# A change to a kernel

A Trainium2 kernel in raw Bass. Each change is traced through the code before it is run; then its result is given, and at the end why.

## The inputs

From the reference program:

~~~python
D_MODEL = 1024
BATCH = 1
SEQ = 512
DEPTH = 1
GLA_HEADS = 4
GLA_DK = 128
GLA_DV = 128
GLA_RANK = 16
GLA_TAU = 16.0
GLA_CHUNK = 64
CONV_CH = D_MODEL // 2
CONV_K = 3
SWA_Q_HEADS = 8
SWA_KV_HEADS = 2
SWA_HEAD_DIM = 64
SWA_WINDOW = 128
D_FF = 2816
FFN_CONV_K = 3
N_BRANCH = 3
EPS = 1e-6
MIX_SIZES = (
    GLA_HEADS * GLA_DK,
    GLA_HEADS * GLA_DK,
    GLA_HEADS * GLA_DV,
    GLA_HEADS * GLA_DV,
    GLA_RANK,
    CONV_CH,
    CONV_CH,
    CONV_CH,
    SWA_Q_HEADS * SWA_HEAD_DIM,
    SWA_KV_HEADS * SWA_HEAD_DIM,
    SWA_KV_HEADS * SWA_HEAD_DIM,
    N_BRANCH * D_MODEL,
)
D_IN_TOTAL = sum(MIX_SIZES)
N_META = 16
D_MIX = 2 * D_MODEL
HG_WIDTH = D_MIX // 2
HG_DK = 128
HG_HEADS = HG_WIDTH // 128
HG_DV = HG_WIDTH // HG_HEADS
HG_KEY = HG_HEADS * HG_DK
HG_CHUNK = 16
M2_WIDTH = D_MIX - HG_WIDTH
M2_HEADDIM = 64
M2_HEADS = M2_WIDTH // M2_HEADDIM
M2_STATE = 128
M2_GROUPS = 2
M2_HPG = M2_HEADS // M2_GROUPS
M2_GN = M2_GROUPS * M2_STATE
M2_CONV = 4
def setup_inputs(seed=0):
    out = dict(first_inputs(seed))
    for name, value in second_inputs(seed + 1).items():
        if name != "x":
            out[name + "_2"] = value
    return out
def setup_inputs(seed=0):
    import zlib
    import numpy as np
    out = dict(_drawn_inputs(seed))
    spreads = {}
    factors = {'gla_b_alpha': 8.0,
     'gla_norm_g': 7.108,
     'swa_sinks': 8.0,
     'g_ffn': 3.373,
     'hg_lb_logits_2': 8.0,
     'hg_norm_w_2': 3.248,
     'm2_conv_b_2': 3.42,
     'm2_d_2': 2.761,
     'ffn_conv_b_2': 4.798}
    for name, (base, spread) in spreads.items():
        noise = np.random.default_rng([zlib.crc32(name.encode()), seed]).standard_normal(out[name].shape)
        drawn = base * np.exp(spread * noise) if base else spread * noise
        out[name] = jnp.asarray(drawn.astype(out[name].dtype))
    for name, factor in factors.items():
        out[name] = (out[name] * factor).astype(out[name].dtype)
    return out
~~~

## The kernel

This version passes the check below. Parts that the changes do not touch are left out, as marked.

~~~python
from contextlib import ExitStack
import numpy as np
import concourse.bass as bass
from concourse import mybir
ALU = mybir.AluOpType
ACT = mybir.ActivationFunctionType
AXX = mybir.AxisListType.X
F32 = mybir.dt.float32
F32R = mybir.dt.float32r
I32 = mybir.dt.int32
P = 128
D = 1024
KD = D // P
SEQ = 512
META = 16
T2 = META + SEQ
BLK = 128
NBLK = SEQ // BLK
BANK = 512
EPS = 1e-6
GLA_H, GLA_C, GLA_RANK, GLA_TAU = 4, 64, 16, 16.0
SWA_G, SWA_T, SWA_HD, SWA_W = 2, 4, 64, 128
CONV_T = 4
FF = 2816
FT = FF // P
HG_H, HG_C, HG_S = 8, 32, 16
M2_T, M2_H, M2_G, M2_P = 8, 16, 2, 64
SUB = BLK // HG_C
USED = META - 4
UNIT = 128
PER = 8
RAW = 3
SPL = 3
AHEAD = SPL - 1
def plan():
    groups = []
    def full(kind, n, matrix, col, op="u", k=KD, k0=0):
        groups.append((kind, n, [(matrix, k0 + i, col, op, i) for i in range(k)]))
# ... lines 39 to 91 left out
NG = len(GROUPS)
FIRST_UNIT = [0]
for _g in GROUPS:
    FIRST_UNIT.append(FIRST_UNIT[-1] + len(_g[2]))
UNITS = [u for g in GROUPS for u in g[2]]
SLABS = -(-len(UNITS) // PER)
GROUP_OF = {(k, i): n for n, (k, i, _) in enumerate(GROUPS)}
ENDS = sorted({FIRST_UNIT[g + 1] - 1 for g in range(NG)}
              | {min(PER * (s + 1), len(UNITS)) - 1 for s in range(SLABS)})
END_NO = {u: n + 1 for n, u in enumerate(ENDS)}
def group_end(g):
    return END_NO[FIRST_UNIT[g + 1] - 1]
def slab_end(s):
    return END_NO[min(PER * (s + 1), len(UNITS)) - 1]
SLOTS1, SLOTS2 = 3, 2
def slot_of(g):
    return g % SLOTS1 if g < FIRST2 else SLOTS1 + (g - FIRST2) % SLOTS2
TURN = []
# ... lines 110 to 114 left out
def columns(g):
    kind = GROUPS[g][0]
    if g < FIRST2 or kind == "down2":
        return META, T2
    return (USED, T2) if kind in ("oh", "om", "up2") else (0, T2)
def base_of(g):
    n = columns(g)[1] - columns(g)[0]
    if g < FIRST2:
        return slot_of(g) * BANK
    first = 2 * BANK * (slot_of(g) - SLOTS1)
    return first if n <= BANK else first + BANK - n // 2
def halves(n):
    return [(0, n)] if n <= BANK else [(0, n // 2), (n // 2, n)]
SSM_SUM = 6 * BANK - T2 // 2
PCOL, NPAR = {}, 0
# ... lines 130 to 136 left out
    after = {g: [] for g in range(NG)}
    def put(kind, idx, *what):
        after[GROUP_OF[(kind, idx)]].extend(what)
# ... lines 140 to 155 left out
        after[g].sort(key=lambda s: s[0] == "prep")
# ... lines 157 to 187 left out
STEPS = schedule()
NORMS = ["g_mix", "g_ffn", "norm1", "norm2", "final"]
TILE_NO = {}
# ... lines 191 to 203 left out
BOTH = ("gr", "hg", "hf", "hq", "up", "up2", "mx", "mb", "mc", "mz")
PART_NO = {g: n + 1 for n, g in enumerate(g for g in range(NG) if GROUPS[g][0] in BOTH)}
def m2_channel(kind, i):
    return i + {"mx": 0, "mb": M2_T, "mc": M2_T + M2_G}[kind]
def norm_columns(which):
    return {"norm2": (USED, T2)}.get(which, (META, T2))
def program(nc, weights, xT, metaT, params, consts, cmask, w_alpha, outT):
    with ExitStack() as ctx:
        def sb(name, shape, dt=F32, scope=ctx):
            return scope.enter_context(nc.sbuf_tensor(name, shape, dt))
        def sem(name):
            return ctx.enter_context(nc.semaphore(name))
        ps = ctx.enter_context(nc.psum_tensor("ps", [P, 8, BANK], F32))
# ... lines 217 to 235 left out
        def pc(name, i=0, rows=P):
            return par[0:rows, PCOL[name] + i:PCOL[name] + i + 1]
        def carve(arena):
            at = [0]
            def take(*shape, at_=None):
                n = int(np.prod(shape))
                a = at[0] if at_ is None else at_
                at[0] = max(at[0], a + n)
                v = arena[:, a:a + n]
                if len(shape) == 2:
                    v = v.rearrange("p (a b) -> p a b", b=shape[1])
                if len(shape) == 3:
                    v = v.rearrange("p (a b c) -> p a b c", b=shape[1], c=shape[2])
                return v
# ... lines 250 to 271 left out
        take, at = carve(arena1[:, :])
# ... lines 273 to 295 left out
        take, at = carve(arena2[:, :])
# ... lines 297 to 300 left out
        KC = take(NBLK, (SUB + 1) * BLK)
# ... lines 302 to 315 left out
        cv = take(2, T2, at_=8 * T2)
        m_cols = take(2, NBLK, M2_H, at_=10 * T2)
        m_colm = take(2, M2_H, at_=10 * T2 + 2 * NBLK * M2_H)
        m_a = take(1, at_=10 * T2 + 2 * NBLK * M2_H + 2 * M2_H)
        m_al = take(2, NBLK, at_=10 * T2 + 2 * NBLK * M2_H + 2 * M2_H + 8)
        m_dte = take(2, NBLK, at_=10 * T2 + 2 * NBLK * M2_H + 2 * M2_H + 24)
        m_dec = take(2, NBLK, at_=10 * T2 + 2 * NBLK * M2_H + 2 * M2_H + 32)
        m_dtm = take(2, at_=10 * T2 + 2 * NBLK * M2_H + 2 * M2_H + 40)
        o2 = 12 * T2
        m_y = take(M2_T, T2, at_=o2)
        o2 += M2_T * T2
        m_bt = take(2, NBLK, P, at_=o2)
        m_btm = take(2, P, at_=o2 + 8 * P)
        m_cb = take(2, NBLK, BLK, at_=o2 + 10 * P)
        m_cbm = take(2, META, at_=o2 + 18 * P)
        o2 += 18 * P + 2 * META
        m_x = take(2, T2, at_=o2)
        o2 += 2 * T2
        m_er = take(2, T2, at_=o2)
        o2 += 2 * T2
        m_at = take(2, NBLK, BLK, at_=o2)
        m_atm = take(2, META, at_=o2 + 8 * BLK)
        o2 += 8 * BLK + 2 * META
        m_xt = take(3, NBLK, P, at_=o2)
        m_xtm = take(3, P, at_=o2 + 12 * P)
        o2 += 15 * P
        m_st = take(NBLK, P, at_=11 * T2)
        assert max(o2, hg_end) <= N3, (o2, hg_end, N3)
        par_in, meta_in, alpha_in = sem("par_in"), sem("meta_in"), sem("alpha_in")
        x_in = [sem(f"x_in{i}") for i in range(KD // 2)]
        w_in = [sem(f"w_in{i}") for i in range(RAW)]
        w_hi_ok, w_lo_ok, unit_end = sem("w_hi_ok"), sem("w_lo_ok"), sem("unit_end")
        acc_free = [sem(f"acc_free{i}") for i in range(SLOTS1 + SLOTS2)]
        dve_chain, act_chain, zeroed = sem("dve_chain"), sem("act_chain"), sem("zeroed")
        sq_ok, sq_added, sum_ok, rstd_ok = sem("sq_ok"), sem("sq_added"), sem("sum_ok"), sem("rstd_ok")
        sq2_ok, sq2_added, meta_sq, meta_sum = sem("sq2_ok"), sem("sq2_added"), sem("meta_sq"), sem("meta_sum")
        first_rstd, scaled_sum = sem("first_rstd"), sem("scaled_sum")
        u_full, u_hi_ok, u_lo_ok = sem("u_full"), sem("u_hi_ok"), sem("u_lo_ok")
        out_ok, out_done = sem("out_ok"), sem("out_done")
        tile_lo = sem("tile_lo")
        act_part, silu_ok, f_ok = sem("act_part"), sem("silu_ok"), sem("f_ok")
        negb_ok, lbd_ok, lbe_ok, lb_ok = sem("negb_ok"), sem("lbd_ok"), sem("lbe_ok"), sem("lb_ok")
        pa_ok, sp_ok, cum_ok, exp_ok, ready = (sem(x) for x in ("pa_ok", "sp_ok", "cum_ok", "exp_ok", "ready"))
        st_a, st_b, st_c, st_d = sem("st_a"), sem("st_b"), sem("st_c"), sem("st_d")
        attn_ok, tok_ok, state_ok, o_ok, r_ok = (sem(x) for x in ("attn_ok", "tok_ok", "state_ok", "o_ok", "r_ok"))
        sw_s, sw_m, sw_e, sw_p, sw_t, sw_pt, sw_o = (sem(f"swa_{x}") for x in
                                                     ("scores", "max", "exp", "prob", "turned", "probT", "out"))
        sv_t, sv_ok, sw_hi, sw_lo = sem("sv_turned"), sem("sv_ok"), sem("swa_hi"), sem("swa_lo")
        ssm_sem = {x: sem("ssm_" + x) for x in
                   ("a0", "dt", "cum", "turned", "cols", "bct", "bt", "cb", "x", "A", "row", "diff", "exp", "alast",
                    "dte", "xt", "attn", "ce", "B", "state", "C", "y", "sq", "sum", "r", "n")}
        block = ctx.enter_context(nc.Block())
        def acc(g, rows=P):
            c0, c1 = columns(g)
            return pf[0:rows, base_of(g):base_of(g) + c1 - c0]
        def product_done(eng, g):
            eng.wait_ge(unit_end, group_end(g))
        def evacuated(eng, g):
            eng.wait_ge(acc_free[slot_of(g)], TURN[g] + 1)
        def sums(which):
            c0, c1 = norm_columns(which)
            first = 7 * BANK if c1 - c0 <= BANK else 7 * BANK - (c1 - c0) // 2
            return first, c1 - c0
        def residual_ready(eng, which, k):
            if which == "g_mix":
                eng.wait_ge(x_in[k // 2], 16)
            else:
                evacuated(eng, GROUP_OF[({"g_ffn": "wo", "norm1": "down", "norm2": "om", "final": "down2"}[which], k)])
        def main(v):
            return v[:, META:T2].rearrange("p (b t) -> p b t", t=BLK)
        @block.sync
        def _(sp):
# ... lines 388 to 391 left out
            for s in range(SLABS):
                if s >= RAW:
                    sp.wait_ge(w_lo_ok, s - RAW + 1)
                n = min(PER, len(UNITS) - PER * s) * UNIT
                sp.dma_start(w_raw[:, s % RAW, 0:n], weights[s, :, 0:n]).then_inc(w_in[s % RAW], 16)
                if s == 0:
# ... lines 398 to 407 left out
        def _(pool):
            for s in range(SLABS):
                n = min(PER, len(UNITS) - PER * s) * UNIT
                pool.wait_ge(w_hi_ok, s + 1)
                nc.gpsimd.tensor_tensor(w_lo[:, s % SPL, 0:n], w_raw[:, s % RAW, 0:n], w_hi[:, s % SPL, 0:n],
                                        ALU.subtract).then_inc(w_lo_ok, 1)
        @block.tensor
        def _(pe):
            def mm(out, lhsT, rhs, start=True, stop=True):
                return nc.tensor.matmul(out, lhsT, rhs, start=start, stop=stop)
            def turn(out, x):
                k = x.shape[0]
                return nc.tensor.transpose(out, x, ident[0:k, 0:k])
# ... lines 421 to 463 left out
            def norm(which):
                first, n = sums(which)
                pe.wait_ge(zeroed, 1)
                pe.wait_ge(sq_added, (KD - 1) * (NORMS.index(which) + 1))
                for a, b in halves(n):
                    last = mm(pf[:, first + a:first + b], ones[:, :], r_bc[:, a:b])
                if which == "norm1":
                    pe.wait_ge(meta_sum, 1)
                    mm(ps[:, 5, 0:META], ones[:, :], ffn[:, 4, 0:META])
                    pe.wait_ge(sq2_added, KD - 1)
                    last = mm(ps[:, 6, :], ones[:, :], ffn[:, 0, :])
                last.then_inc(sum_ok, 1)
            def prep(n):
                if n < GLA_H:
                    if n == 0:
                        evacuated(pe, GROUP_OF[("ga", 0)])
                        pe.wait_ge(alpha_in, 16)
                    else:
                        pe.wait_ge(sp_ok, n)
                    mm(ps[:, 7, :], wal[0:GLA_RANK, n * P:(n + 1) * P], ga_sb[0:GLA_RANK, :]).then_inc(pa_ok, 1)
# ... lines 484 to 514 left out
            def head_b(n):
                gla = n < GLA_H
                kt, vt = (g_ktok, g_vtok) if gla else (h_ktok, h_vtok)
                pe.wait_ge(tok_ok, n + 1)
                pe.wait_ge(attn_ok, n + 1)
                if not gla:
                    mm(ps[:, 7, 272:400], h_ktm[0:META, :], h_vtm[0:META, :])
                for b in range(NBLK - 1):
                    last = mm(ps[:, 4, b * BLK:(b + 1) * BLK], kt[:, b, :], vt[:, b, :])
                last.then_inc(st_b, 1)
# ... lines 525 to 537 left out
            def head_d(n):
                gla = n < GLA_H
                pe.wait_ge(o_ok, n + 1)
                last = mm(ps[:, 6, :], ones[:, :], g_osq if gla else h_osq[:, META:T2])
                if not gla:
                    last = mm(ps[:, 7, 416:432], ones[:, :], h_osq[:, 0:META])
                last.then_inc(st_d, 1)
            def swa_v():
                evacuated(pe, GROUP_OF[("sv", 0)])
                for b in range(NBLK):
                    last = turn(ps[:, 4, b * P:(b + 1) * P], s_vf[:, b * P:(b + 1) * P])
                last.then_inc(sv_t, 1)
# ... lines 550 to 564 left out
            def swa_b(n):
                b = n // SWA_G
                pe.wait_ge(sw_p, n + 1)
                if n:
                    pe.wait_ge(sw_pt, n)
                for t in range(SWA_T):
                    for j in range(1 if b == 0 else 0, 2):
                        col = 6 * BANK + 256 * t + BLK * j
                        last = turn(pf[:, col:col + BLK], s_P[:, t, j * BLK:(j + 1) * BLK])
                last.then_inc(sw_t, 1)
            def swa_c(n):
                b, g = n // SWA_G, n % SWA_G
                lo = slice(SWA_HD * g, SWA_HD * (g + 1))
                pe.wait_ge(sw_pt, n + 1)
                if n:
                    pe.wait_ge(sw_lo, n)
                for t in range(SWA_T):
                    js = range(1 if b == 0 else 0, 2)
                    for j in js:
                        last = mm(ps[lo, 3, t * BLK:(t + 1) * BLK], s_vtok[:, b - 1 + j, lo], s_PT[:, t, j, :],
                                  start=(j == js[0]), stop=(j == 1))
                last.then_inc(sw_o, 1)
            S = ssm_sem
            def ssm_dt():
                pe.wait_ge(S["cum"], 1)
                pe.wait_ge(r_ok, GLA_H + HG_H)
                for i, v in enumerate((ac_t, dt_t)):
                    for b in range(NBLK):
                        turn(ps[:, 7, 64 * i + 16 * b:64 * i + 16 * b + 16],
                             v[0:M2_H, META + b * BLK:META + (b + 1) * BLK])
                    last = turn(ps[0:META, 7, 128 + 16 * i:144 + 16 * i], v[0:M2_H, 0:META])
                last.then_inc(S["turned"], 1)
            def ssm_bc(g):
                pe.wait_ge(S["x"], 2 * M2_G if g else 2 * M2_G)
                pe.wait_ge(S["cols"], 1)
                if g:
                    pe.wait_ge(S["bt"], g)
                    pe.wait_ge(S["cb"], g)
                for b in range(NBLK):
                    cols = slice(META + b * BLK, META + (b + 1) * BLK)
                    turn(ps[:, 4, b * P:(b + 1) * P], m_bc[:, g, cols])
                    mm(ps[:, 5, b * P:(b + 1) * P], m_bc[:, g, cols], m_bc[:, 2 + g, cols])
                turn(ps[0:META, 7, 0:128], m_bc[:, g, 0:META])
                mm(ps[0:META, 7, 128:144], m_bc[:, g, 0:META], m_bc[:, 2 + g, 0:META]).then_inc(S["bct"], 1)
            def ssm_a(t):
# ... lines 610 to 613 left out
                else:
                    pe.wait_ge(S["y"], t)
                    pe.wait_ge(S["state"], t)
                for i in range(2):
                    pick = ident[0:M2_H, 2 * t + i:2 * t + i + 1].broadcast_to((M2_H, P))
# ... lines 619 to 623 left out
            def ssm_b(t):
                g = t // 4
                pe.wait_ge(S["xt"], t + 1)
                mm(ps[:, 7, 160:288], m_btm[0:META, g, :], m_xtm[0:META, 2, :])
                for b in range(NBLK - 1):
                    last = mm(ps[:, 6, b * P:(b + 1) * P], m_bt[:, g, b, :], m_xt[:, 2, b, :])
                last.then_inc(S["B"], 1)
            def ssm_c(t):
                pe.wait_ge(S["state"], t + 1)
                pe.wait_ge(S["attn"], t + 1)
                for i in range(2):
                    rows = slice(M2_P * i, M2_P * (i + 1))
                    for b in range(NBLK):
                        out = ps[rows, 4, b * P:(b + 1) * P]
                        mm(out, m_xt[:, 1, b, rows], m_at[:, i, b, :], stop=False)
                        mm(out, m_st[:, b, rows], m_er[:, i, META + b * BLK:META + (b + 1) * BLK], start=False)
                    last = mm(ps[rows, 7, 288:304], m_xtm[0:META, 1, rows], m_atm[0:META, i, :])
                last.then_inc(S["C"], 1)
            def ssm_sum(t):
                pe.wait_ge(S["sq"], t + 1)
                if t == 0:
                    pe.wait_ge(S["state"], M2_T)
                if t == 4:
                    pe.wait_ge(S["r"], 1)
                for a, b in halves(T2):
                    last = mm(pf[:, SSM_SUM + a:SSM_SUM + b], ones[:, :], cv[:, t % 2, a:b],
                              start=(t % 4 == 0), stop=(t % 4 == 3))
                last.then_inc(S["sum"], 1)
            stages = {"norm": norm, "group": group, "prep": prep, "head_a": head_a, "head_b": head_b,
                      "head_c": head_c, "head_d": head_d, "swa_v": lambda _: swa_v(), "swa_a": swa_a,
# ... lines 654 to 659 left out
        def _(act):
            chain = [0]
            table = [None]
            def f(out, in_, func, **k):
                if func in (ACT.Tanh, ACT.Sigmoid, ACT.Silu):
                    table[0] = func
                return nc.scalar.activation(out, in_, func, **k)
            def exp_ln():
                if table[0] != "exp_ln":
                    nc.scalar.preload_act_table_set("natural_log_exp_and_others")
                    table[0] = "exp_ln"
            def link(ins):
                chain[0] += 1
                ins.then_inc(act_chain, 1)
                act.wait_ge(act_chain, chain[0])
            split = [0]
            def split_weights(g):
                until = min(SLABS, (FIRST_UNIT[g + 1] - 1) // PER + AHEAD + 1)
                for s in range(split[0], until):
                    n = min(PER, len(UNITS) - PER * s) * UNIT
                    act.wait_ge(w_in[s % RAW], 16 * (s // RAW + 1))
                    if s >= SPL:
                        act.wait_ge(unit_end, slab_end(s - SPL))
                    f(w_hi[:, s % SPL, 0:n], w_raw[:, s % RAW, 0:n], ACT.Copy).then_inc(w_hi_ok, 1)
                split[0] = max(split[0], until)
            conv_no = [0]
            def group(g):
# ... lines 687 to 693 left out
                if kind == "ga":
                    f(ga_sb[0:GLA_RANK, :], x[0:GLA_RANK, :], ACT.Copy).then_inc(free, 1)
                elif kind == "gq":
                    if i:
                        act.wait_ge(ready, i)
                    f(qf1, x, ACT.Copy, scale=float(P) ** -0.5).then_inc(free, 1)
                elif kind == "gk":
                    f(kf1, x, ACT.Copy).then_inc(free, 1)
                elif kind in ("gv", "hi"):
                    n = i if kind == "gv" else GLA_H + i
                    if i:
                        act.wait_ge(st_a, n)
                    f(vf1 if kind == "gv" else vf2, x, ACT.Copy).then_inc(free, 1)
                elif kind in ("gr", "hg"):
                    gate = (g_gate if kind == "gr" else h_gate)[:, i % 2, :]
                    if i >= 2:
                        act.wait_ge(tile_lo, TILE_NO[("y" if kind == "gr" else "v", i - 2)])
                    f(gate, x, ACT.Tanh, scale=0.5).then_inc(act_part, 1)
                elif kind in ("hf", "hq"):
                    act.wait_ge(ready, GLA_H + max(i - 1, 0))
                    if i == 0:
                        act.wait_ge(lb_ok, 1)
                    f((f2 if kind == "hf" else q2)[i % 2], x, ACT.Tanh, scale=0.5).then_inc(act_part, 1)
                elif kind == "sk":
                    act.wait_ge(ready, GLA_H)
                    f(s_k, x, ACT.Copy).then_inc(free, 1)
                elif kind == "sv":
                    f(s_vf, x, ACT.Copy).then_inc(free, 1)
                elif kind == "sq":
                    f(s_q[:, i, :], x, ACT.Copy, scale=float(SWA_HD) ** -0.5).then_inc(free, 1)
                elif kind == "cc":
                    if i == 0:
                        act.wait_ge(tile_lo, TILE_NO[("y", GLA_H - 1)])
                    else:
                        evacuated(act, GROUP_OF[("cx", i - 1)])
                    f(c_c, x, ACT.Copy).then_inc(free, 1)
                elif kind == "gate":
                    m, br = i
# ... lines 732 to 737 left out
                elif kind in ("up", "up2"):
# ... lines 739 to 744 left out
                    if kind == "up":
                        f(dst, x, ACT.Identity, scale=pc("fconv", 3 * c + 2)).then_inc(act_part, 1)
                    else:
                        f(dst, x[:, META - USED:], ACT.Identity, scale=pc("fconv2", 3 * c + 2),
                          bias=pc("fconvb2", c)).then_inc(act_part, 1)
                    if half:
                        evacuated(act, g - 1)
                        f(ffn[:, 4 + j % 2, :], ffn[:, (j % 2) * 2, :], ACT.Silu).then_inc(silu_ok, 1)
                elif kind == "dt":
# ... lines 754 to 758 left out
                    link(f(sp1[0:M2_H, :], y, ACT.Abs, bias=b))
                    f(dt_t[0:M2_H, :], y, ACT.Relu, bias=b).then_inc(free, 1)
                    link(f(sp1[0:M2_H, :], sp1[0:M2_H, :], ACT.Exp, scale=-1.0))
                    f(sp1[0:M2_H, :], sp1[0:M2_H, :], ACT.Ln, bias=ones[0:M2_H, 0:1]).then_inc(ssm_sem["dt"], 1)
                elif kind in ("mb", "mc", "mx"):
                    c = m2_channel(kind, i)
# ... lines 765 to 770 left out
                    evacuated(act, g)
                    f(cv[:, 1, :], cv[:, 0, :], ACT.Tanh, scale=0.5).then_inc(silu_ok, 1)
                elif kind == "mz":
                    if i >= 2:
                        act.wait_ge(ssm_sem["sum"], i - 1)
                    else:
                        act.wait_ge(ssm_sem["x"], 2 * M2_G + M2_T)
                    f(cv[:, i % 2, :], x, ACT.Tanh, scale=0.5).then_inc(act_part, 1)
            def root(out, x, n):
                link(f(out, x, ACT.Ln, scale=1.0 / n, bias=pc("eps")))
                return f(out, out, ACT.Exp, scale=-0.5)
# ... lines 782 to 799 left out
            def norm(which):
# ... lines 801 to 809 left out
                if which == "norm1":
# ... lines 811 to 814 left out
                    link(f(r_bc[:, META:T2], t, ACT.Ln, scale=1.0 / D, bias=pc("eps")))
                    f(r_bc[:, :], r_bc[:, :], ACT.Exp, scale=-0.5).then_inc(rstd_ok, 1)
                    c0, n = 0, T2
                else:
                    root(r_bc[:, 0:n], pf[:, first:first + n], D).then_inc(rstd_ok, 1)
                if which != "final":
                    for k in range(KD):
                        act.wait_ge(u_full, KD * i + k + 1)
                        f(u_hi[:, k, c0:c1], full[:, k % 2, 0:n], ACT.Copy).then_inc(u_hi_ok, 1)
            def bounds(_):
                act.wait_ge(lbd_ok, 1)
                f(lb, lb, ACT.Exp).then_inc(lbe_ok, 1)
            def prep(n):
                exp_ln()
                if n < GLA_H:
# ... lines 830 to 835 left out
                    f(gt1, gt1, ACT.Ln, bias=ones[:, 0:1])
                    f(gt2, x, ACT.Relu, scale=-1.0, bias=negb[:, n:n + 1]).then_inc(sp_ok, 1)
                    act.wait_ge(cum_ok, n + 1)
                    s = 1.0 / GLA_TAU
                    f(ge[:, 0, :], ge[:, 0, :], ACT.Exp, scale=-s)
                    f(ge[:, 1, :], ge[:, 1, :], ACT.Exp, scale=s)
                    f(ge[:, 2, :], ge[:, 2, :], ACT.Exp, scale=s)
                    f(ge[:, 3, :], gcum, ACT.Exp, scale=-s).then_inc(exp_ok, 1)
                else:
                    act.wait_ge(f_ok, n - GLA_H + 1)
# ... lines 846 to 848 left out
                    f(e2[:, 1, :], bc2, ACT.Exp, scale=-1.0)
                    f(h_mid, h_mid, ACT.Exp).then_inc(exp_ok, 1)
            def head_a(n):
                act.wait_ge(st_a, n + 1)
                gla = n < GLA_H
                f(g_ktok if gla else h_ktok, ps[:, 5, :].rearrange("p (b t) -> p b t", t=BLK), ACT.Copy)
                last = f(g_vtok if gla else h_vtok, ps[:, 6, :].rearrange("p (b t) -> p b t", t=BLK), ACT.Copy)
                if not gla:
                    act.wait_ge(attn_ok, n + 1)
                    f(h_ktm[0:META, :], ps[0:META, 7, 16:144], ACT.Copy)
                    last = f(h_vtm[0:META, :], ps[0:META, 7, 144:272], ACT.Copy)
                last.then_inc(tok_ok, 1)
            def head_c(n):
# ... lines 862 to 869 left out
                else:
                    for func, dst in ((ACT.Copy, h_o), (ACT.Square, h_osq)):
                        f(dst[:, META:T2], ps[:, 5, :], func)
                        last = f(dst[:, 0:META], ps[:, 7, 400:416], func)
                last.then_inc(o_ok, 1)
            def head_d(n):
                exp_ln()
                act.wait_ge(st_d, n + 1)
                if n < GLA_H:
                    last = root(g_or, ps[:, 6, :], P)
                else:
                    f(h_or[:, META:T2], ps[:, 6, :], ACT.Ln, scale=1.0 / P, bias=pc("eps"))
                    link(f(h_or[:, 0:META], ps[:, 7, 416:432], ACT.Ln, scale=1.0 / P, bias=pc("eps")))
                    last = f(h_or, h_or, ACT.Exp, scale=-0.5)
                last.then_inc(r_ok, 1)
            def swa_v(_):
                act.wait_ge(sv_t, 1)
                f(s_vtok, ps[:, 4, :].rearrange("p (b t) -> p b t", t=P), ACT.Copy).then_inc(sv_ok, 1)
            def swa_a(n):
                c0 = SWA_W if n < SWA_G else 0
                act.wait_ge(sw_m, n + 1)
                if n:
                    act.wait_ge(sw_t, n)
                else:
                    act.wait_ge(st_c, GLA_H)
                for t in range(SWA_T):
                    f(s_P[:, t, c0:], s_L[:, t, c0:], ACT.Exp, bias=s_small[:, 1, t:t + 1],
                      accum_out=s_small[:, 3, t:t + 1])
                f(s_small[:, 4, :], s_small[:, 2, :], ACT.Exp).then_inc(sw_e, 1)
            def swa_b(n):
                act.wait_ge(sw_t, n + 1)
                j = 1 if n < SWA_G else 0
                if n:
                    act.wait_ge(sw_o, n)
                f(s_PT[:, :, j:, :], pf[:, 6 * BANK:8 * BANK].rearrange("p (t j c) -> p t j c", j=2, c=BLK)[:, :, j:, :],
                  ACT.Copy).then_inc(sw_pt, 1)
            S = ssm_sem
            def ssm_dt(_):
                act.wait_ge(S["turned"], 1)
                f(m_cols, ps[:, 7, 0:128].rearrange("p (a b h) -> p a b h", a=2, b=NBLK), ACT.Copy)
                f(m_colm[0:META], ps[0:META, 7, 128:160].rearrange("p (a h) -> p a h", a=2), ACT.Copy)\
                    .then_inc(S["cols"], 1)
            def ssm_bc(g):
                act.wait_ge(S["bct"], g + 1)
                if g == 0:
                    act.wait_ge(tile_lo, TILE_NO[("v", HG_H - 1)])
                f(m_bt[:, g], ps[:, 4, :].rearrange("p (b t) -> p b t", t=P), ACT.Copy)
                act.wait_ge(S["cb"], g + 1)
                f(m_btm[0:META, g, :], ps[0:META, 7, 0:128], ACT.Copy).then_inc(S["bt"], 1)
            def ssm_a(t):
                act.wait_ge(S["A"], t + 1)
                for i in range(2):
                    f(m_er[:, i, META:T2], ps[:, 4 + i, :], ACT.Exp)
                    ends = ps[:, 4 + i, :].rearrange("p (b t) -> p b t", t=BLK)[:, :, BLK - 1]
                    f(m_al[:, i, :], ends, ACT.Copy)
                    last = f(m_dec[:, i, :], ends, ACT.Exp)
                last.then_inc(S["row"], 1)
                act.wait_ge(S["diff"], t + 1)
                f(m_at, m_at, ACT.Exp)
                f(m_atm[0:META], m_atm[0:META], ACT.Exp)
                f(m_dte, m_dte, ACT.Exp)
                f(m_dtm[0:META, :], m_dtm[0:META, :], ACT.Exp).then_inc(S["exp"], 1)
            def ssm_norm(g):
                exp_ln()
                act.wait_ge(S["sum"], 4 * g + 4)
                act.wait_ge(S["C"], M2_T)
                root(m_er[:, g, :], pf[:, SSM_SUM:SSM_SUM + T2], SEQ).then_inc(S["r"], 1)
            stages = {"square": square, "norm": norm, "bounds": bounds, "group": group, "prep": prep, "head_a": head_a, "head_c": head_c,
                      "head_d": head_d, "swa_v": swa_v, "swa_a": swa_a, "swa_b": swa_b, "ssm_dt": ssm_dt,
                      "ssm_bc": ssm_bc, "ssm_a": ssm_a, "ssm_norm": ssm_norm}
            for kind, i in STEPS:
                if kind in stages:
                    nc.scalar.drain()
                    stages[kind](i)
        @block.vector
        def _(dve):
            chain = [0]
            V = nc.vector
            S = ssm_sem
            def link(ins):
                chain[0] += 1
                ins.then_inc(dve_chain, 1)
                dve.wait_ge(dve_chain, chain[0])
            def tt(out, a, b, op):
                return V.tensor_tensor(out, a, b, op)
            def mul(out, a, b):
                return V.tensor_tensor(out, a, b, ALU.mult)
            def half_mul(out, a, b):
                return V.scalar_tensor_tensor(out=out, in0=a, scalar=0.5, in1=b, op0=ALU.mult, op1=ALU.mult)
            def madd(out, a, s, b):
                return V.scalar_tensor_tensor(out=out, in0=a, scalar=s, in1=b, op0=ALU.mult, op1=ALU.add)
            def twice_silu(out, th, x):
                return V.scalar_tensor_tensor(out=out, in0=th, scalar=1.0, in1=x, op0=ALU.add, op1=ALU.mult)
            def parts(hi, lo, x):
                link(V.tensor_copy(hi, x))
                tt(lo, x, hi, ALU.subtract).then_inc(tile_lo, 1)
            def group(g):
                kind, i, _ = GROUPS[g]
                free = acc_free[slot_of(g)]
                x = acc(g)
                if kind in BOTH:
                    dve.wait_ge(act_part, PART_NO[g])
                elif kind in ("y", "wo", "down", "oh", "om", "down2", "cx", "cb"):
                    product_done(dve, g)
                if kind in ("gr", "hg"):
                    gate = (g_gate if kind == "gr" else h_gate)[:, i % 2, :]
                    twice_silu(gate, gate, x).then_inc(free, 1)
                elif kind == "hf":
                    V.tensor_scalar(f2[i % 2], f2[i % 2], lb1[:, i:i + 1], lb[:, i:i + 1], ALU.mult, ALU.add).then_inc(free, 1)
                    dve.wait_ge(free, TURN[g] + 1)
                    V.tensor_scalar(k2, f2[i % 2], -1.0, 1.0, ALU.mult, ALU.add).then_inc(f_ok, 1)
                elif kind == "hq":
                    twice_silu(q2[i % 2], q2[i % 2], x).then_inc(free, 1)
                elif kind == "cx":
# ... lines 984 to 987 left out
                    dve.wait_ge(free, TURN[g] + 1)
                    link(V.tensor_scalar(c_y, c_u[:, 2:], pc("conv", 3 * i + 2), None, ALU.mult))
                    link(madd(c_y, c_u[:, 1:SEQ + 1], pc("conv", 3 * i + 1), c_y))
                    link(madd(c_y, c_u[:, 0:SEQ], pc("conv", 3 * i), c_y))
# ... lines 992 to 1033 left out
                elif kind in ("mb", "mc", "mx"):
# ... lines 1035 to 1041 left out
                    link(twice_silu(out, cv[:, 1, :], dst))
                    V.tensor_scalar(out, out, 0.5, None, ALU.mult).then_inc(S["x"], 1)
                elif kind == "mz":
                    z = cv[:, i % 2, :]
                    twice_silu(z, z, x).then_inc(free, 1)
                    dve.wait_ge(free, TURN[g] + 1)
                    link(half_mul(m_y[:, i, :], m_y[:, i, :], z))
                    mul(z, m_y[:, i, :], m_y[:, i, :]).then_inc(S["sq"], 1)
            def square(which_k):
                which, k = which_k
# ... lines 1052 to 1084 left out
                def scaled(out, k, g, cols, r):
                    return V.scalar_tensor_tensor(out=out, in0=h_res[:, k, cols], scalar=g, in1=r,
                                                  op0=ALU.mult, op1=ALU.mult)
                def gain(k):
                    if two:
                        scaled(full[:, k % 2, 0:META], k, pc("norm1", k), slice(0, META), r_bc[:, 0:META])
                        return scaled(full[:, k % 2, META:T2], k, gain1[:, k:k + 1], slice(META, T2), r_bc[:, META:T2])
                    return scaled(full[:, k % 2, 0:n], k, pc(which, k), slice(c0, c1), r_bc[:, 0:n])
                def low(k):
                    dve.wait_ge(u_hi_ok, KD * i + k + 1)
                    tt(u_lo[:, k, c0:c1], full[:, k % 2, 0:n], u_hi[:, k, c0:c1], ALU.subtract)\
                        .then_inc(u_lo_ok, 1)
# ... lines 1097 to 1111 left out
            def bounds(_):
                a, b = PCOL["lb0"], PCOL["lb1"]
                tt(lb, par[:, b:b + HG_H], par[:, a:a + HG_H], ALU.subtract).then_inc(lbd_ok, 1)
                dve.wait_ge(lbe_ok, 1)
                link(V.tensor_scalar(lb, lb, 1.0, None, ALU.add))
                link(V.reciprocal(lb, lb))
                link(V.tensor_scalar(lb1, lb, -0.5, 0.5, ALU.mult, ALU.add))
                tt(lb, lb, lb1, ALU.add).then_inc(lb_ok, 1)
            def second_start(part):
                if part == 0:
                    for k in range(KD):
                        V.scalar_tensor_tensor(out=h_res[:, k, META:T2], in0=h_res[:, k, META:T2],
                                               scalar=pc("g_final", k), in1=e2[:, 0, META:T2],
                                               op0=ALU.mult, op1=ALU.mult)
                else:
                    V.memset(KC, 0.0)
                    V.memset(h_attn, 0.0)
                    V.memset(h_am, 0.0)
                    V.memset(h_step, 0.0)
                    V.memset(h_head, 0.0)
            def bc(v, n):
                return v.unsqueeze(len(v.shape)).broadcast_to(tuple(v.shape) + (n,))
            def prep(n):
                if n < GLA_H:
# ... lines 1136 to 1141 left out
                    tt(e[1], cum, bc(cum[:, :, GLA_C // 2 - 1], GLA_C), ALU.subtract)
                    tt(e[2], cum, bc(cum[:, :, GLA_C - 1], GLA_C), ALU.subtract).then_inc(cum_ok, 1)
                    dve.wait_ge(exp_ok, n + 1)
                    evacuated(dve, GROUP_OF[("gq", n)])
# ... lines 1146 to 1165 left out
                link(V.tensor_copy(h_mid, whole[:, :, HG_S - 1]))
                tt(whole[:, :, 0:HG_S], whole[:, :, 0:HG_S], bc(h_mid, HG_S), ALU.subtract).then_inc(cum_ok, 1)
                dve.wait_ge(exp_ok, n + 1)
                dve.wait_ge(st_c, n)
                kc = KC.rearrange("p b (c t) -> p b c t", t=BLK + HG_C)
                def sub(v):
                    return v[:, META:T2].rearrange("p (b c t) -> p b c t", c=SUB, t=HG_C)
                def four(v):
                    return v.rearrange("p (b c) -> p b c", c=SUB)
# ... lines 1175 to 1195 left out
            def head_a(n):
                gla = n < GLA_H
                dve.wait_ge(st_a, n + 1)
                m4 = msk[:, :].unsqueeze(1).broadcast_to((P, NBLK, BLK))
                last = V.copy_predicated(g_attn if gla else h_attn, m4,
                                         ps[:, 4, :].rearrange("p (b t) -> p b t", t=BLK))
                if not gla:
                    last = V.copy_predicated(h_am[0:META, :], msk[0:META, 0:META], ps[0:META, 7, 0:16])
                last.then_inc(attn_ok, 1)
# ... lines 1205 to 1218 left out
            def head_d(n):
                gla = n < GLA_H
                dve.wait_ge(r_ok, n + 1)
                i = n if gla else n - GLA_H
                o, r, gate = (g_o, g_or, g_gate) if gla else (h_o, h_or, h_gate)
                hi, lo = (y_hi, y_lo) if gla else (v_hi, v_lo)
                link(V.scalar_tensor_tensor(out=o, in0=o, scalar=pc("gla_norm" if gla else "hg_norm", i), in1=r,
                                            op0=ALU.mult, op1=ALU.mult))
                link(half_mul(o, o, gate[:, i % 2, :]))
                parts(hi[:, i, :], lo[:, i, :], o)
            def swa_a(n):
# ... lines 1230 to 1238 left out
                link(tt(s_small[:, 0, :], s_small[:, 0, :], sink, ALU.max))
                V.tensor_scalar(s_small[:, 1, :], s_small[:, 0, :], -1.0, None, ALU.mult)
                tt(s_small[:, 2, :], sink, s_small[:, 0, :], ALU.subtract).then_inc(sw_m, 1)
                dve.wait_ge(sw_e, n + 1)
                link(tt(s_small[:, 5, :], s_small[:, 3, :], s_small[:, 4, :], ALU.add))
                link(V.reciprocal(s_small[:, 5, :], s_small[:, 5, :]))
                mul(s_P[:, :, c0:], s_P[:, :, c0:], bc(s_small[:, 5, :], 256 - c0)).then_inc(sw_p, 1)
            def swa_c(n):
                b, g = n // SWA_G, n % SWA_G
                rows = slice(SWA_HD * g, SWA_HD * (g + 1))
                dve.wait_ge(sw_o, n + 1)
                x = ps[rows, 3, :].rearrange("p (t c) -> p t c", c=BLK)
                hi = y_hi[rows, 8:12, b * BLK:(b + 1) * BLK]
                link(V.tensor_copy(hi, x))
                tt(y_lo[rows, 8:12, b * BLK:(b + 1) * BLK], x, hi, ALU.subtract).then_inc(sw_lo, 1)
            def ssm_dt(_):
                V.memset(m_cb, 0.0)
                link(V.memset(m_cbm, 0.0))
            def ssm_bc(g):
                dve.wait_ge(S["bct"], g + 1)
                m4 = msk[:, :].unsqueeze(1).broadcast_to((P, NBLK, BLK))
                V.copy_predicated(m_cb[:, g], m4, ps[:, 5, :].rearrange("p (b t) -> p b t", t=BLK))
                V.copy_predicated(m_cbm[0:META, g, :], msk[0:META, 0:META], ps[0:META, 7, 128:144])\
                    .then_inc(S["cb"], 1)
            def ssm_a(t):
                g, h0 = t // 4, 2 * t
                rm = slice(0, META)
                dve.wait_ge(S["A"], t + 1)
                dve.wait_ge(S["cols"], 1)
                dve.wait_ge(S["row"], t + 1)
                for i in range(2):
                    for b in range(NBLK):
                        V.tensor_scalar(m_at[:, i, b, :], ps[:, 4 + i, b * BLK:(b + 1) * BLK],
                                        m_cols[:, 0, b, h0 + i:h0 + i + 1], 0.0, ALU.subtract, ALU.min)
                    V.tensor_scalar(m_atm[rm, i, :], ps[rm, 7, 16 * i:16 * i + 16], m_colm[rm, 0, h0 + i:h0 + i + 1],
                                    0.0, ALU.subtract, ALU.min)
                    tt(m_dtm[rm, i:i + 1], ps[rm, 7, 16 * i + 15:16 * i + 16], m_colm[rm, 0, h0 + i:h0 + i + 1],
                       ALU.subtract)
                tt(m_dte, m_al, m_cols[:, 0, :, h0:h0 + 2].rearrange("p b i -> p i b"), ALU.subtract)\
                    .then_inc(S["diff"], 1)
                for i in range(2):
                    mul(m_er[:, i, META:T2], m_er[:, i, META:T2], m_bc[:, 2 + g, META:T2])
                xt = ps[:, 6, :].rearrange("p (b i d) -> p b i d", b=NBLK, i=2)
                xtm = ps[rm, 7, 32:160].rearrange("p (i d) -> p i d", i=2)
                split = "p b (i d) -> p b i d"
                mul(m_xt[:, 1].rearrange(split, i=2), xt, bc(m_cols[:, 1, :, h0:h0 + 2], M2_P))
                mul(m_xtm[rm, 1, :].rearrange("p (i d) -> p i d", i=2), xtm, bc(m_colm[rm, 1, h0:h0 + 2], M2_P))
                dve.wait_ge(S["exp"], t + 1)
                mul(m_dte, m_dte, m_cols[:, 1, :, h0:h0 + 2].rearrange("p b i -> p i b"))
                link(mul(m_dtm[rm, :], m_dtm[rm, :], m_colm[rm, 1, h0:h0 + 2]))
                mul(m_xt[:, 2].rearrange(split, i=2), xt, bc(m_dte.rearrange("p i b -> p b i"), M2_P))
                mul(m_xtm[rm, 2, :].rearrange("p (i d) -> p i d", i=2), xtm, bc(m_dtm[rm, :], M2_P))\
                    .then_inc(S["xt"], 1)
                for i in range(2):
                    mul(m_at[:, i], m_at[:, i], m_cb[:, g])
                    last = mul(m_atm[rm, i, :], m_atm[rm, i, :], m_cbm[rm, g, :])
                last.then_inc(S["attn"], 1)
            def ssm_b(t):
                dve.wait_ge(S["B"], t + 1)
                link(V.tensor_copy(m_st[:, 0, :], ps[:, 7, 160:288]))
                for b in range(NBLK - 1):
                    for i in range(2):
                        c = slice(M2_P * i, M2_P * (i + 1))
                        last = madd(m_st[:, b + 1, c], m_st[:, b, c], m_dec[:, i, b:b + 1],
                                    ps[:, 6, b * P + M2_P * i:b * P + M2_P * (i + 1)])
                    if b < NBLK - 2:
                        link(last)
                last.then_inc(S["state"], 1)
            def ssm_c(t):
                dve.wait_ge(S["C"], t + 1)
                madd(m_y[:, t, META:T2], m_x[:, t % 2, META:T2], pc("m2d", t), ps[:, 4, :])
                madd(m_y[:, t, 0:META], m_x[:, t % 2, 0:META], pc("m2d", t), ps[:, 7, 288:304]).then_inc(S["y"], 1)
            def ssm_norm(g):
                dve.wait_ge(S["r"], g + 1)
                product_done(dve, GROUP_OF[("oh", KD - 1)])
                for t in range(4 * g, 4 * g + 4):
                    y = m_y[:, t, :]
                    link(V.scalar_tensor_tensor(out=y, in0=y, scalar=pc("m2norm", t), in1=m_er[:, g, :],
                                                op0=ALU.mult, op1=ALU.mult))
                    parts(v_hi[:, t, :], v_lo[:, t, :], y)
            stages = {"square": square, "norm": norm, "bounds": bounds, "second_start": second_start, "group": group, "prep": prep, "head_a": head_a, "head_b": head_b,
# ... lines 1320 to 1339 left out
    def rows_of(name, k):
        if name == "w_swa_o":
            return np.r_[k * SWA_HD:(k + 1) * SWA_HD, (k + SWA_T) * SWA_HD:(k + SWA_T + 1) * SWA_HD]
        return slice(k * P, (k + 1) * P)
    def cols_of(col):
        if isinstance(col, tuple):
            return np.r_[col[0]:col[0] + SWA_HD, col[1]:col[1] + SWA_HD]
        return slice(col, col + P)
# ... lines 1348 to 1354 left out
    def put(name, v):
        p[:, PCOL[name]:PCOL[name] + v.shape[1]] = v
    def tiles(v):
        return v.reshape(-1, P).T
    def taps(v):
        return v.reshape(v.shape[0], -1, P).transpose(2, 1, 0).reshape(P, -1)
# ... lines 1361 to 1379 left out
def kernel(**inputs):
    import concourse.bacc as bacc
    from concourse.bass_utils import run_bass_kernel_spmd
    arrays = lay_out({k: np.asarray(v) for k, v in inputs.items()})
    nc = bacc.Bacc("TRN2", target_bir_lowering=False, num_devices=1)
    args = [nc.dram_tensor(k, v.shape, mybir.dt.from_np(v.dtype), kind="ExternalInput").ap()
            for k, v in arrays.items()]
    out = nc.dram_tensor("outT", (D, SEQ), F32, kind="ExternalOutput").ap()
    program(nc, *args, out)
    r = run_bass_kernel_spmd(nc, [arrays], core_ids=[0])
    return np.ascontiguousarray(r.results[0]["outT"].T)[None]
~~~

## The check

Each version is built for the chip and then run in the instruction-level simulator with its race detector on. The run must end, and the outputs must be finite and agree with the reference within bounds. A version can fail by a data race, a semaphore race, a deadlock, NaN or inf, wrong values, a read of memory that it has not written, or a refusal by the build. The simulator fills memory that was never written with NaN and refuses most reads of bytes that still belong to an earlier tile.

## Change 1, to the kernel above

~~~diff
--- before.py
+++ after.py
@@ -363,7 +363,7 @@
         sv_t, sv_ok, sw_hi, sw_lo = sem("sv_turned"), sem("sv_ok"), sem("swa_hi"), sem("swa_lo")
         ssm_sem = {x: sem("ssm_" + x) for x in
                    ("a0", "dt", "cum", "turned", "cols", "bct", "bt", "cb", "x", "A", "row", "diff", "exp", "alast",
-                    "dte", "xt", "attn", "ce", "B", "state", "C", "y", "sq", "sum", "r", "n")}
+                    "decay", "dte", "xt", "attn", "ce", "B", "state", "C", "y", "sq", "sum", "r", "n")}
         block = ctx.enter_context(nc.Block())
         def acc(g, rows=P):
             c0, c1 = columns(g)
@@ -922,13 +922,21 @@
                     f(m_er[:, i, META:T2], ps[:, 4 + i, :], ACT.Exp)
                     ends = ps[:, 4 + i, :].rearrange("p (b t) -> p b t", t=BLK)[:, :, BLK - 1]
                     f(m_al[:, i, :], ends, ACT.Copy)
-                    last = f(m_dec[:, i, :], ends, ACT.Exp)
+                    f(m_dec[:, i, :], ends, ACT.Exp)
+                    last = f(m_atm[0:META, i, :], ps[0:META, 7, 16 * i:16 * i + 16], ACT.Relu, scale=-1.0,
+                             bias=m_colm[0:META, 0, 2 * t + i:2 * t + i + 1])
                 last.then_inc(S["row"], 1)
                 act.wait_ge(S["diff"], t + 1)
-                f(m_at, m_at, ACT.Exp)
-                f(m_atm[0:META], m_atm[0:META], ACT.Exp)
                 f(m_dte, m_dte, ACT.Exp)
                 f(m_dtm[0:META, :], m_dtm[0:META, :], ACT.Exp).then_inc(S["exp"], 1)
+                for i in range(2):
+                    h = 2 * t + i
+                    for b in range(NBLK):
+                        last = f(m_at[:, i, b, :], ps[:, 4 + i, b * BLK:(b + 1) * BLK], ACT.Relu, scale=-1.0,
+                                 bias=m_cols[:, 0, b, h:h + 1])
+                link(last)
+                f(m_atm[0:META], m_atm[0:META], ACT.Exp, scale=-1.0)
+                f(m_at, m_at, ACT.Exp, scale=-1.0).then_inc(S["decay"], 1)
             def ssm_norm(g):
                 exp_ln()
                 act.wait_ge(S["sum"], 4 * g + 4)
@@ -1267,11 +1275,6 @@
                 dve.wait_ge(S["cols"], 1)
                 dve.wait_ge(S["row"], t + 1)
                 for i in range(2):
-                    for b in range(NBLK):
-                        V.tensor_scalar(m_at[:, i, b, :], ps[:, 4 + i, b * BLK:(b + 1) * BLK],
-                                        m_cols[:, 0, b, h0 + i:h0 + i + 1], 0.0, ALU.subtract, ALU.min)
-                    V.tensor_scalar(m_atm[rm, i, :], ps[rm, 7, 16 * i:16 * i + 16], m_colm[rm, 0, h0 + i:h0 + i + 1],
-                                    0.0, ALU.subtract, ALU.min)
                     tt(m_dtm[rm, i:i + 1], ps[rm, 7, 16 * i + 15:16 * i + 16], m_colm[rm, 0, h0 + i:h0 + i + 1],
                        ALU.subtract)
                 tt(m_dte, m_al, m_cols[:, 0, :, h0:h0 + 2].rearrange("p b i -> p i b"), ALU.subtract)\
@@ -1289,6 +1292,7 @@
                 mul(m_xt[:, 2].rearrange(split, i=2), xt, bc(m_dte.rearrange("p i b -> p b i"), M2_P))
                 mul(m_xtm[rm, 2, :].rearrange("p (i d) -> p i d", i=2), xtm, bc(m_dtm[rm, :], M2_P))\
                     .then_inc(S["xt"], 1)
+                dve.wait_ge(S["decay"], t + 1)
                 for i in range(2):
                     mul(m_at[:, i], m_at[:, i], m_cb[:, g])
                     last = mul(m_atm[rm, i, :], m_atm[rm, i, :], m_cbm[rm, g, :])
~~~

### Trace

**Step 1. Hunks.**
- Hunk 1 adds the name `"decay"` to `ssm_sem`, one more semaphore.
- Hunk 2 (ScalarE, `ssm_a`) makes the `m_dec` Exp no longer `last`. A Relu from bank 7, partitions 0:16, into `m_atm` is added per `i` and carries `S["row"]`. The Exps of `m_at` and `m_atm` between `diff` and `exp` go. After `exp` come eight Relus from banks 4 and 5 into `m_at`, a `link`, and two Exps with `scale=-1.0`, the last raising `decay`.
- Hunk 3 (VectorE, `ssm_a`) removes the tensor_scalars that wrote `m_at` and `m_atm`. The `m_dtm` and `m_dte` subtractions stay.
- Hunk 4 adds `dve.wait_ge(S["decay"], t + 1)` before the products with `m_cb` and `m_cbm`.

**Step 2. The new semaphore.**
Names become 27 in `ssm_sem`; the printed others come to several dozen, well under the 256 that a NeuronCore has. `decay` has one incrementer, once per `ssm_a(t)`, so it reads 1 after t=0, 4 after t=3 and 8 after t=7. The only waiter asks for `t + 1`. No other increment can meet that wait.

**Step 3. The arithmetic.**
The old value was exp(min(ps − c, 0)). ACTIVATE computes func(scale·in + bias), so Relu gives max(c − ps, 0). For ps = −5 and c = −3 it gives 2, and Exp with scale −1 gives exp(−2); the old form gave exp(min(−2, 0)), the same. For ps = −3 and c = −5, Relu gives 0 and the result is 1 in both. The values stay bounded above by 1, so no overflow arises from entries above the diagonal. The sign agrees for `m_atm` also.

**Step 4. Operands and indices.**
`m_cols = take(2, NBLK, M2_H)` is [128, 2, 4, 16], so `m_cols[:, 0, b, h:h + 1]` is [128, 1]. With t=0 h is 0, 1; with t=3 it is 6, 7; with t=7 it is 14, 15, in range. `m_colm[0:META, 0, 2*t+i:...]` is [16, 1], matching partitions 0:16 of input and output. The outputs are `m_at[:, i, b, :]`, [128, 128], and `m_atm[0:META, i, :]`, [16, 16]. A pointer bias in SBUF and a PSUM fp32 input are legal for ScalarE. Relu is among the functions that the Trainium skill (ScalarE: Activation LUTs) lists as present in every table set, so it forces no wrong table between Exps.

**Step 5. Are the biases written and visible to ScalarE?**
`ssm_dt` on ScalarE writes `m_cols` and `m_colm` from bank 7. Does ScalarE need a wait on `cols` to read its own write? The stage loop issues `nc.scalar.drain()` before every stage, and `ssm_dt` is a separate stage from `ssm_a`. The drain closes the same-engine read. Further, PE `ssm_bc` waits for `cols`, and its `bct` is awaited by ScalarE in `ssm_bc`, which must itself precede use of `m_bt`.

**Step 6. `m_atm`: Relu, then Exp.**
At t=0 the Relus for i=0 and i=1 run, the second raising `row` to 1. VectorE waits `row` ≥ 1, then raises `diff` to 1; ScalarE waits `diff` ≥ 1. That round trip covers both Relus, since ScalarE is strict FIFO and the increment sits on the later one. The Exp of `m_atm` comes later still, after `link(last)`. The former Copy and Exp of `m_al` and `m_dec` are likewise ahead of the same `row` increment. Middle and last trips are the same with 4 and 8.

**Step 7. `m_at`: eight Relus, then one Exp.**
`link(last)` increments `act_chain` on completion of the eighth and waits for it. The seven before it complete first on the FIFO. The Exp then reads all of `m_at` in place and raises `decay`; the `m_atm` Exp precedes it. VectorE multiplies `m_at` and `m_atm` only after the `decay` wait. Could a read of half-exponentiated data occur? The increment is on the last Exp, so no.

**Step 8. Overwriting the earlier head pair.**
ScalarE writes `m_atm` at trip t+1 while PE `ssm_c(t)` might still read it? ScalarE first waits `A`, and PE `ssm_a` waits `S["y"] ≥ t` for its own t, which VectorE raises after `S["C"]`. At t=4 that is y=4, hence C=4, so reads of trip 3 are finished. The same chain orders the VectorE product writes.

On the first trip, `m_at` lies in `arena2`, shared with the HG buffers. ScalarE waits in `ssm_bc` for `tile_lo` of `("v", HG_H - 1)`, the last VectorE write of the last HG head, before it goes on, and PE is past its HG work by `bct`. The HG carve and the first branch of PE `ssm_a` are left out, so exact aliases cannot be listed.

**Step 9. Bank 7 on ScalarE.**
The new reads fall after `A` ≥ t+1 and before `row`. VectorE reads bank 7 for `m_dtm` only after `wait_ge(S["row"], t + 1)`. Its bank 7 reads from the trip before, in `ssm_b` and `ssm_c`, precede `state` and `y`, which PE awaited before `A`. PE next writes bank 7 in `ssm_b`, behind `xt`. No two engines meet there.

**Step 10. Banks 4 and 5, now read late.**
During the eight Relus VectorE may read `ps[:, 6, :]` and bank 7, which are other banks. Once `xt` is up PE runs `ssm_b`, writing 7 and 6, again disjoint. `ssm_c` writes bank 4; it waits `attn` ≥ t+1, and `attn` now follows `decay`. The next PE `ssm_a` rewrites 4 and 5 behind `y`.

What of `ssm_sum`, at columns 2808 to 3336, touching banks 5 and 6? At t=0 it waits `state` ≥ 8. VectorE raises `state` in `ssm_b`, a later stage than `ssm_a(7)`, where it has already waited `decay` ≥ 8. That closes it. Projection accumulators of the second half sit in banks 0 to 3 by `base_of`. The schedule is left out, but `ssm_b` after `ssm_a` is forced by `xt` feeding `B`.

**Step 11. Possible cycle.**
ScalarE needs `diff`, then nothing further up to `decay`. VectorE raises `diff` before waiting `exp`, and raises `xt` before waiting `decay`. Neither `exp` nor `decay` depends on `xt` or `attn`. No cycle.

**Step 12. Removed VectorE work.**
The deleted instructions carried no increment. `m_dtm` and `m_dte` keep their inputs: `m_al` is behind `row`, and their results go through `diff` and `exp`. The later `m_dtm` product keeps its `link`. The xt products still read bank 6 with PE held off by `xt`.

**Step 13. Weighing.**
No fault was followed to a failure. The riskiest access is ScalarE's late read of banks 4 and 5 after `exp`; `dve.wait_ge(S["decay"], t + 1)`, ahead of `attn` and of `ssm_b`'s `state`, closes it against PE. What remains open is the unseen first-trip aliasing in `arena2`. The forecast is that this version passes.

Verdict before the run: it passes the check (chance of passing: 90 in 100).

### Result

The version passed the check. It also gave the right result on a Trainium2 chip.

## Why change 1 passed

A near version failed with a data race:

~~~text
PsumBankConflict: PSUM bank conflict (core 0): Activation READ(ps) and the earlier DVE READ(ps) both use PSUM bank 7, partitions 0-31, and nothing orders them: the earlier instruction is DVE instruction #869 and engine Activation is only synchronized with DVE instructions through #865.
Prior Instruction I-19207 : DVE TensorTensor out=[dt.float32@arena2_set+17728:[[18144, 16], [1, 128]]] in=[dt.float32@ps_set+3616:[[4096, 16], [1, 128]], dt.float32@arena2_set+5424:[[18144, 16], [1, 2], [0, 64]]] op=AluOpType.mult 
[cut]
~~~

From that version to this one (the hunks that bear on the fault; 4 others are left out):

~~~diff
--- before.py
+++ after.py
@@ -928,5 +923,7 @@
                     ends = ps[:, 4 + i, :].rearrange("p (b t) -> p b t", t=BLK)[:, :, BLK - 1]
                     f(m_al[:, i, :], ends, ACT.Copy)
-                    last = f(m_dec[:, i, :], ends, ACT.Exp)
+                    f(m_dec[:, i, :], ends, ACT.Exp)
+                    last = f(m_atm[0:META, i, :], ps[0:META, 7, 16 * i:16 * i + 16], ACT.Relu, scale=-1.0,
+                             bias=m_colm[0:META, 0, 2 * t + i:2 * t + i + 1])
                 last.then_inc(S["row"], 1)
                 act.wait_ge(S["diff"], t + 1)
@@ -936,8 +933,9 @@
                     h = 2 * t + i
                     for b in range(NBLK):
-                        f(m_at[:, i, b, :], ps[:, 4 + i, b * BLK:(b + 1) * BLK], ACT.Exp, bias=m_neg[:, b, h:h + 1])
-                    last = f(m_atm[0:META, i, :], ps[0:META, 7, 16 * i:16 * i + 16], ACT.Exp,
-                             bias=m_negm[0:META, h:h + 1])
-                last.then_inc(S["decay"], 1)
+                        last = f(m_at[:, i, b, :], ps[:, 4 + i, b * BLK:(b + 1) * BLK], ACT.Relu, scale=-1.0,
+                                 bias=m_cols[:, 0, b, h:h + 1])
+                link(last)
+                f(m_atm[0:META], m_atm[0:META], ACT.Exp, scale=-1.0)
+                f(m_at, m_at, ACT.Exp, scale=-1.0).then_inc(S["decay"], 1)
             def ssm_norm(g):
                 exp_ln()
~~~

The easiest place to break is bank 7, partitions 0-15, which both ScalarE and VectorE read in `ssm_a`. This version reads it on ScalarE in the Relu into `m_atm`, whose second copy carries `last.then_inc(S["row"], 1)`. VectorE starts its bank 7 reads of the trip after `dve.wait_ge(S["row"], t + 1)`. Its reads from the trip before are behind `y`, which PE awaits before `A`.

The near version read bank 7 on ScalarE after `exp`. ScalarE then knew VectorE only through `diff`. Its message names VectorE #869, a multiply reading `ps_set+3616` (7·512 + 32) over 16 partitions: the `m_xtm[rm, 1, :]` product on `xtm`. Counting back over that product, the `m_xt[:, 1]` product and two `m_er` products gives #865, likely the `m_dte` subtraction that raises `diff`. Nothing ordered #869 with the late ScalarE read. The message treats two reads of one bank as a conflict, and the Trainium skill (PSUM — Partial Sum Buffer) says the same of bank × quadrant, reads against reads included.

The eight Relus left after `exp` read banks 4 and 5, where VectorE no longer reads in that stage; PE's write of bank 4 waits for `attn`, which follows `decay`.

The trace in hindsight. The forecast was right. Step 9 decided it: the ScalarE reads of bank 7 end before `row`, and VectorE waits for `row`. It lists VectorE's other bank 7 reads as those "in `ssm_b` and `ssm_c`" and leaves out the two `xtm` products of `ssm_a`, the first of which is the access the near version collided with; the same `row` wait covers them. Step 13 ranked banks 4 and 5 as riskiest, while the near run failed on bank 7. Steps 8 and 10 rested partly on left-out lines, the `arena2` carve, the start of PE `ssm_a` and the schedule; the pass shows no fault from them in the simulator, and the chip run gave the right result.

To carry over. When PSUM reads move from one engine to another, list every access of the other engines to that bank and quadrant, reads included, before and after the moved read, and check that each is ordered with it.
